# A change to a kernel

A Trainium2 kernel in raw Bass. Each change is traced through the code before it is run; then its result is given, and at the end why.

## The inputs

From the reference program:

~~~python
D_MODEL = 1024
BATCH = 1
SEQ = 512
DEPTH = 2
DEC_BATCH = 8
DEC_SEQ = 8
PAST_LEN = 4096
PAGE_SIZE = 128
N_META = 16
N_MIXERS = 2
SC_WIDTH = 3
CF_WIDTH = 31
D_SC = D_MODEL
D_CF = D_MODEL
N_GROUPS = 4
EXPERTS_PER_GROUP = 8
N_EXPERTS = N_GROUPS * EXPERTS_PER_GROUP
TOP_K = 2
D_EXPERT = D_MODEL // 4
ALPHA = float((2 * DEPTH) ** 0.25)
BETA = float((8 * DEPTH) ** -0.25)
N_A = (DEPTH + 1) // 2
N_B = DEPTH // 2
LN_EPS = 1e-5
kernel_name = "hybrid_shortconv_conformer_hmoe_step"
_drawn_inputs = setup_inputs
def setup_inputs(seed: int = 0) -> dict:
    key = jax.random.key(seed)
    ks = jax.random.split(key, 32)
    f32 = jnp.float32
    nrm = lambda k, shape, s: jax.random.normal(k, shape, f32) * s
    d, F = D_MODEL, D_EXPERT
    return {
        "x_prompt": nrm(ks[0], (BATCH, SEQ, d), 1.0),
        "x_sample": nrm(ks[1], (DEC_BATCH, DEC_SEQ, d), 1.0),
        "state_conv_a": nrm(ks[2], (N_A, DEC_BATCH, SC_WIDTH - 1, D_SC), 1.0),
        "state_conv_b": nrm(ks[3], (N_B, DEC_BATCH, CF_WIDTH - 1, D_CF), 1.0),
        "meta_tokens": nrm(ks[4], (N_META, d), 1.0),
        "sc_w_in": nrm(ks[5], (N_A, d, 3 * D_SC), d ** -0.5),
        "sc_conv_w": nrm(ks[6], (N_A, SC_WIDTH, D_SC), SC_WIDTH ** -0.5),
        "sc_w_out": nrm(ks[7], (N_A, D_SC, d), BETA * D_SC ** -0.5),
        "cf_w_pw1": nrm(ks[8], (N_B, d, 2 * D_CF), d ** -0.5),
        "cf_b_pw1": nrm(ks[9], (N_B, 2 * D_CF), 0.02),
        "cf_conv_w": nrm(ks[10], (N_B, CF_WIDTH, D_CF), CF_WIDTH ** -0.5),
        "cf_conv_b": nrm(ks[11], (N_B, D_CF), 0.02),
        "cf_ln_g": 1.0 + nrm(ks[12], (N_B, D_CF), 0.02),
        "cf_ln_b": nrm(ks[13], (N_B, D_CF), 0.02),
        "cf_w_pw2": nrm(ks[14], (N_B, D_CF, d), BETA * D_CF ** -0.5),
        "cf_b_pw2": nrm(ks[15], (N_B, d), 0.02),
        "ln1_g": 1.0 + nrm(ks[16], (DEPTH, d), 0.02),
        "ln1_b": nrm(ks[17], (DEPTH, d), 0.02),
        "ln2_g": 1.0 + nrm(ks[18], (DEPTH, d), 0.02),
        "ln2_b": nrm(ks[19], (DEPTH, d), 0.02),
        "rt_group_w": nrm(ks[20], (DEPTH, d, N_GROUPS), d ** -0.5),
        "rt_group_b": nrm(ks[21], (DEPTH, N_GROUPS), 0.01),
        "rt_expert_w": nrm(ks[22], (DEPTH, d, N_EXPERTS), d ** -0.5),
        "rt_expert_b": nrm(ks[23], (DEPTH, N_EXPERTS), 0.01),
        "moe_w_gate": nrm(ks[24], (DEPTH, N_EXPERTS, d, F), d ** -0.5),
        "moe_w_up": nrm(ks[25], (DEPTH, N_EXPERTS, d, F), d ** -0.5),
        "moe_w_down": nrm(ks[26], (DEPTH, N_EXPERTS, F, d), BETA * F ** -0.5),
    }
def setup_inputs(seed=0):
    import zlib
    import numpy as np
    out = dict(_drawn_inputs(seed))
    spreads = {}
    factors = {'cf_conv_b': 5.497,
     'cf_ln_g': 17.641,
     'cf_ln_b': 37.373,
     'cf_b_pw2': 16.217,
     'rt_group_b': 114.414,
     'rt_expert_b': 6.693}
    for name, (base, spread) in spreads.items():
        noise = np.random.default_rng([zlib.crc32(name.encode()), seed]).standard_normal(out[name].shape)
        drawn = base * np.exp(spread * noise) if base else spread * noise
        out[name] = __import__('jax').numpy.asarray(drawn.astype(out[name].dtype))
    for name, factor in factors.items():
        out[name] = (out[name] * factor).astype(out[name].dtype)
    return out
~~~

## The kernel

This version passes the check below. Parts that the changes do not touch are left out, as marked.

~~~python
from contextlib import ExitStack
import concourse.bass as bass
from concourse import mybir
ALU = mybir.AluOpType
ACT = mybir.ActivationFunctionType
F32 = mybir.dt.float32
F32R = mybir.dt.float32r
I32 = mybir.dt.int32
U32 = mybir.dt.uint32
BF16 = mybir.dt.bfloat16
AX = mybir.AxisListType.X
P = 128
# ... lines 13 to 15 left out
def build_decoder_step(nc, x_prompt, x_sample, state_a, state_b, meta, sc_w_in, sc_conv_w, sc_w_out,
# ... lines 17 to 20 left out
    NS, DS, _ = x_sample.shape
    META = meta.shape[0]
    DEPTH, E, _, F = w_gate.shape
# ... lines 24 to 28 left out
    T = NP + NS * DS
    NT = -(-T // P)
# ... lines 31 to 42 left out
    R = P // 2
    TILES = (PAIRS - E) // R + E
    NDUO = -(-TILES // 2)
    CAP = -(-T // R)
# ... lines 47 to 53 left out
    SLOTS = 5
    EARLY = SLOTS
# ... lines 56 to 59 left out
    with ExitStack() as ctx:
        def sb(name, shape, dt=F32):
            return ctx.enter_context(nc.sbuf_tensor(name, shape, dt))
        def sem(name):
            return ctx.enter_context(nc.semaphore(name))
        ps = ctx.enter_context(nc.psum_tensor("ps", [P, 8, BANK], F32))
        B_TURN, B_RANK, B_LOGIT = 6, 4, 5
# ... lines 67 to 87 left out
        WORK = 4656
        ARENA = 2 * C * T + 4 * KC * P + WORK
# ... lines 90 to 97 left out
        work = arena[:, ARENA - WORK:ARENA]
        lnp = sb("lnp", [P, 2, D])
        hist_a = sb("hist_a", [P, C, NS * HA])
        NV = KA * C + 2 * C + 3 * C + 2 * DEPTH * C
        cvec = sb("cvec", [P, NV + KB * C])
        rw = sb("rw", [P, DEPTH, C, G + E])
        rb = sb("rb", [P, DEPTH, G + E])
        ones16 = sb("ones16", [P, P], BF16)
        before16 = sb("before16", [P, P], BF16)
        pick16 = sb("pick16", [P, NT, E], BF16)
        ident = sb("ident", [P, P])
        keep_h = sb("keep_h", [P, P])
        ident4 = sb("ident4", [P, R // 2])
        ones = sb("ones", [P, P])
        eps = sb("eps", [P, 1])
        iota_p = sb("iota_p", [P, 2])
        iota_m = sb("iota_m", [P, EG])
        valid = sb("valid", [P, NT])
        fold = sb("fold", [P, DEPTH, 2, G + E])
        logit = sb("logit", [P, NT, G + E])
        r_small = sb("r_small", [P, 24, NT])
        r_g = sb("r_g", [P, 3, NT, G])
        r_goh = sb("r_goh", [P, NT, G])
        pick = sb("pick", [P, 2, NT, E])
        gates = sb("gates", [P, 2, NT])
        posf = sb("posf", [P, 2, NT])
# ... lines 124 to 132 stand in the diff
        evens = sb("evens", [P, NDUO])
        tab = sb("tab", [1, T_LAST + 2], I32)
        iota_n = sb("iota_n", [P, P])
        blank = sb("blank", [P, 1])
        ids = sb("ids", [P, 2, NT])
        id_parts = sb("id_parts", [P, 2, 2 * NT])
        posh = sb("posh", [P, 2, 2 * NT], U32)
        poshf = sb("poshf", [P, 2, 2 * NT])
        idt = sb("idt", [P, NDUO])
        yidx = sb("yidx", [P, NDUO], U32)
        xidx = sb("xidx", [P, NDUO], U32)
        now = sb("now", [P, 2], U32)
        spare = sb("spare", [P, 1])
        bn = sb("bn", [P, NT, 2, 6])
        mv = sb("mv", [P, NT, 2])
        sd = sb("sd", [P, NT, 2])
        u_in = [work[:, i * LA:(i + 1) * LA] for i in range(2)]
        c_sb = [work[:, 2 * LA + i * T:2 * LA + (i + 1) * T] for i in range(2)]
        acc_a = work[:, 2 * LA + 2 * T:2 * LA + 2 * T + LA - HA]
        hT = arena[:, 0:C * T].rearrange("p (c t) -> p c t", c=C)
        NG, WN = T // DS, HB + DS
        NPG = NP // DS
        assert NP % DS == 0 and HALF % DS == 0 and NG - NPG == NS
        at = C * T
        windows = [arena[:, at + i * NG * WN:at + (i + 1) * NG * WN].rearrange("p (g w) -> p g w", w=WN) for i in range(2)]
        squares = [arena[:, j * T:(j + 1) * T] for j in range(C)]
# ... lines 159 to 187 left out
        SUMMED = [3, 0, 1, 2, 4, 5, 6, 7]
# ... lines 189 to 192 left out
        xT = work[:, 2 * D:3 * D].rearrange("p (k n) -> p k n", n=P)
# ... lines 194 to 200 left out
        FK = F // P
        UNIT = 2 * 2 * F
        assert FK * D == 2 * UNIT and C == 8 and FK == 2
        NCH = C // 2
        at = 0
        w_gu = arena[:, at:at + 2 * NCH * UNIT].rearrange("p (x c n) -> p x c n", x=2, c=NCH)
        at += 2 * NCH * UNIT
        w_dn = arena[:, at:at + 2 * FK * D].rearrange("p (x k n) -> p x k n", x=2, k=FK)
        at += 2 * FK * D
        x_rows, xT_e, y_rows = [arena[:, at + i * D:at + (i + 1) * D] for i in range(3)]
        at += 3 * D
        silu_sb, hid, hidT = [arena[:, at + i * F:at + (i + 1) * F] for i in range(3)]
        assert at + 3 * F <= ARENA
        xT_e = xT_e.rearrange("p (k n) -> p k n", n=P)
        hidT = hidT.rearrange("p (k n) -> p k n", k=FK)
        tail = ring[:, SHARED * SLOT:SHARED * SLOT + 6 * D]
        picked = [tail[:, 2 * D * b:2 * D * (b + 1)] for b in range(3)] + [work[:, 2 * D * b:2 * D * (b + 1)] for b in range(2)]
        at = C * T
        gate_y = [[arena[:, at + (2 * t + c) * P:at + (1 + 2 * t + c) * P] for c in range(2)] for t in range(NT)]
        assert C * T + 2 * NT * P <= 2 * NCH * UNIT
        def z_bank(t):
            return (4, 0, 2)[t % 3]
        assert len(picked) == NT and C * T + DIAGS * P + C * SB >= 6 * D
        rb_k = pick[:].rearrange("p c t e -> p (c t e)")[:, 0:C * (G + E)].rearrange("p (k g) -> p k g", k=C)
        r_e = work[:, 0:6 * NT * EG].rearrange("p (i t e) -> p i t e", t=NT, e=EG)
# ... lines 226 to 233 stand in the diff
        assert NT * P + 2 * NT * NDUO <= 1536 and 3584 + 2 * NT * NDUO <= WORK
        LOW_IDS = 5
        assert 2 * T + 2 < 1 << (LOW_IDS + 8)
        B_IDS = 3
        vrows = work[0:NV, 0:P]
        KBR = KB * C // 2
        cfrows = [work[0:KBR, P * (1 + i):P * (2 + i)] for i in range(2)]
        harows = work[0:NS * HA, 3 * P:3 * P + D]
        x_dram = nc.dram_tensor("x_rows_dram", (T, D), F32).ap()
        y_dram = nc.dram_tensor("y_rows_dram", (PAIRS, D), F32).ap()
        def sc_tap(k, j): return cvec[:, k * C + j:k * C + j + 1]
        def bias_a(j): return cvec[:, KA * C + j:KA * C + j + 1]
        def bias_g(j): return cvec[:, KA * C + C + j:KA * C + C + j + 1]
        def conv_b(j): return cvec[:, KA * C + 2 * C + j:KA * C + 2 * C + j + 1]
        def cln_g(j): return cvec[:, KA * C + 3 * C + j:KA * C + 3 * C + j + 1]
        def cln_b(j): return cvec[:, KA * C + 4 * C + j:KA * C + 4 * C + j + 1]
        def ln1_col(l, i): return cvec[:, KA * C + (5 + 2 * l + i) * C:KA * C + (6 + 2 * l + i) * C]
        def cf_tap(k, j): return cvec[:, NV + j * KB + k:NV + j * KB + k + 1]
        h_turn = h[:].rearrange("p t (q k) -> p t k q", k=C)
        def seqs(ap, width):
            return ap.rearrange("p (s w) -> p s w", w=width)
        h_loaded = [sem(f"h_loaded{t}") for t in range(NT)]
        rows_loaded = sem("rows_loaded")
        gates_made = sem("gates_made")
        fold_in, fold_done, fold_read = sem("fold_in"), sem("fold_done"), sem("fold_read")
# ... lines 259 to 272 left out
        pe_conv_read = sem("pe_conv_read")
        taps_stored, taps_laid = sem("taps_stored"), sem("taps_laid")
        rows_stored, rows_laid = sem("rows_stored"), [sem(f"rows_laid{b}") for b in range(3)]
        hist_loaded, hist_turned, hist_read = sem("hist_loaded"), sem("hist_turned"), sem("hist_read")
        first_loaded = sem("first_loaded")
        slot_loaded = [sem(f"slot_loaded{i}") for i in range(SLOTS)]
        weights_ready = sem("weights_ready")
        mixer_slots_used = sem("mixer_slots_used")
        h_turned = sem("h_turned")
        hT_act, hT_dve = sem("hT_act"), sem("hT_dve")
        q_done = sem("q_done")
        c_copied, cv_done, a_mixed = sem("c_copied"), sem("cv_done"), sem("a_mixed")
        kept = sem("kept")
        g_done = sem("g_done")
        sig_done, glu_done, spread = sem("sig_done"), sem("glu_done"), sem("spread")
        keep_b = sem("keep_b")
        conv_step, conv_done = sem("conv_step"), sem("conv_done")
        sums_done, centred, squared, mean_squared = sem("sums_done"), sem("centred"), sem("squared"), sem("mean_squared")
        vars_done, var_kept, csd_ready = sem("vars_done"), sem("var_kept"), sem("csd_ready")
        normed, b_mixed = sem("normed"), sem("b_mixed")
        state_turned, state_act, state_out = sem("state_turned"), sem("state_act"), sem("state_out")
        proj_done, z_done = sem("proj_done"), sem("z_done")
        h_scaled = sem("h_scaled")
        h_mul = sem("h_mul")
        var_ready, sd_ready, rstd_ready = sem("var_ready"), sem("sd_ready"), sem("rstd_ready")
        ln_gained, ln_done = sem("ln_gained"), sem("ln_done")
# ... lines 299 to 304 stand in the diff
        pool_step = sem("pool_step")
        L = range(DEPTH)
        x_loaded = [sem(f"x_loaded{l}") for l in L]
        x_turned = [sem(f"x_turned{l}") for l in L]
        xT_ready = [sem(f"xT_ready{l}") for l in L]
        silu_done = [sem(f"silu_done{l}") for l in L]
        hid_done = [sem(f"hid_done{l}") for l in L]
        hid_turned = [sem(f"hid_turned{l}") for l in L]
        hidT_ready = [sem(f"hidT_ready{l}") for l in L]
        gu_ready, gu_used = [[sem(f"{n}{l}") for l in L] for n in ("gu_ready", "gu_used")]
        dn_ready, dn_used = [[sem(f"{n}{l}") for l in L] for n in ("dn_ready", "dn_used")]
        y_copied = [sem(f"y_copied{l}") for l in L]
        y_stored = [sem(f"y_stored{l}") for l in L]
        x_at, y_at = [[sem(f"{n}{l}") for l in L] for n in ("x_at", "y_at")]
        y_fetched = [sem(f"y_fetched{t}") for t in range(NT)]
        alpha_laid, gates_laid, products_over = sem("alpha_laid"), sem("gates_laid"), sem("products_over")
        combined = sem("combined")
        out_stored = sem("out_stored")
        NWIN, NWOUT = C // WIN_BLOCKS, 2
        NPW, NPW2 = -(-C // PW_BLOCKS), 2
        MIX_SLOTS = [NWIN + NWOUT, NPW + NPW2]
        SEQ_MIX = [0, MIX_SLOTS[0] + E]
        SEQ_EXP = [MIX_SLOTS[0], MIX_SLOTS[0] + E + MIX_SLOTS[1]]
        MIX_PLACES = [(0, 1, 2, 0, 1, 2), (0, 2, 0, 1, 2)]
        assert [len(v) for v in MIX_PLACES] == MIX_SLOTS
        def place(n):
# ... lines 331 to 358 left out
        def gu_chunk(rank, c):
            return ring_gu[:, bass.ds(rank % SLOTS, 1), 0:2, c, :].rearrange("p s u (i f) -> p s u i f", i=2)
        def down_chunk(rank, k):
            return ring_dn[:, bass.ds(rank % SLOTS, 1), 2, k, :]
        def as_gu(ap):
            return ap.rearrange("p (o i u f) -> p o u i f", o=1, u=2, i=2)
        def record(engine, s, first=0, n=2):
# ... lines 366 to 380 left out
        def _(sp):
# ... lines 382 to 448 left out
            for layer in L:
                if layer > 0:
                    sp.wait_ge(tab_ready, layer)
                for i in range(MIX_SLOTS[layer] + SLOTS):
# ... lines 453 to 479 left out
                    else:
                        rank = i - MIX_SLOTS[layer]
                        load_expert(layer, rank)
# ... lines 483 to 780 left out
        def _(pool):
            done = [0]
            def step(ins):
                done[0] += 1
                ins.then_inc(pool_step, 1)
                pool.wait_ge(pool_step, done[0])
            step(nc.gpsimd.memset(ident[:], 0.0))
            nc.gpsimd.affine_select(out=ident[:], in_=ident[:], compare_op=ALU.not_equal, fill=1.0, base=0,
                                    pattern=[[-1, P]], channel_multiplier=1).then_inc(consts_made, 1)
            step(nc.gpsimd.memset(before16[:], 1.0))
            nc.gpsimd.affine_select(out=before16[:], in_=before16[:], compare_op=ALU.is_gt, fill=0.0, base=0,
                                    pattern=[[1, P]], channel_multiplier=-1).then_inc(consts_made, 1)
            step(nc.gpsimd.memset(valid[:], 1.0))
            nc.gpsimd.affine_select(out=valid[:], in_=valid[:], compare_op=ALU.is_gt, fill=0.0, base=T,
                                    pattern=[[-P, NT]], channel_multiplier=-1).then_inc(consts_made, 1)
            for dst, base, down in ((iota_m[:], -64, 0), (iota_p[:, 0:1], 0, 1), (iota_p[:, 1:2], 0, R), (iota_n[:], 0, 0),
# ... lines 797 to 799 left out
            for dst, by in ((steps, R), (evens, 2)):
# ... lines 801 to 820 left out
            def split_lo(p):
                for c in range(2):
                    i = 2 * p.index + c
                    pool.wait_ge(w_hi_ready, i + 1)
                    nc.gpsimd.tensor_tensor(w_lo[:, i % 2], raw_chunk(p, c), w_hi[:, i % 2].bitcast(F32),
                                            ALU.subtract).then_inc(w_lo_ready, 1)
# ... lines 827 to 829 left out
            def experts(l):
                x_bound, y_bound = pool.to_reg(T - 1), pool.to_reg(PAIRS - 1)
                def at_column(i, column, s, copied):
                    nc.gpsimd.tensor_copy(now[:, i:i + 1], column[:, bass.ds(s, 1)]).then_inc(copied[l], 1)
                    pool.wait_ge(copied[l], s + 1)
                    nc.gpsimd.tensor_tensor(spare[:], blank[:], blank[:], ALU.subtract)
# ... lines 836 to 857 left out
                for t in range(NT):
                    for c in range(2):
                        nc.gpsimd.tensor_scalar(gate_y[t][c], ident[:], gates[:, c, t:t + 1], None,
# ... lines 861 to 863 left out
            nc.gpsimd.tensor_scalar(keep_h[:], ident[:], ALPHA, None, ALU.mult).then_inc(alpha_laid, 1)
            Q = QUARTER
            step(nc.gpsimd.tensor_tensor(ident4[:], ident[:, 0:Q], ident[:, Q:2 * Q], ALU.add))
            step(nc.gpsimd.tensor_tensor(ident4[:], ident4[:], ident[:, 2 * Q:3 * Q], ALU.add))
            step(nc.gpsimd.tensor_tensor(ident4[:], ident4[:], ident[:, 3 * Q:4 * Q], ALU.add))
# ... lines 869 to 884 left out
            def lay_diags(b):
# ... lines 886 to 890 left out
                nc.gpsimd.tensor_tensor(diags[b][:, 0:n].rearrange("p q (g c) -> p q g c", g=4),
                                        ident4[:].unsqueeze(1).unsqueeze(1).to_broadcast(shape),
                                        taps.unsqueeze(3).to_broadcast(shape), ALU.mult).then_inc(diag_ready, 1)
            for layer in L:
                if layer == 1:
# ... lines 896 to 899 left out
                    for t in range(NT):
                        n = ROWS[t]
                        pool.wait_ge(h_mul, t + 1)
                        nc.gpsimd.tensor_tensor(h[0:n, t, :], h[0:n, t, :], stage[0:n, :], ALU.add).then_inc(h_scaled, 1)
# ... lines 904 to 924 left out
                if layer == 0:
# ... lines 926 to 928 left out
                    for j in range(C):
                        pool.wait_ge(out_hi_ready, C + j + 1)
                        nc.gpsimd.tensor_tensor(out_lo[1][:, j, :], raw[:, j, :], out_hi[1][j][:].bitcast(F32),
                                                ALU.subtract).then_inc(out_lo_ready[1], 1)
                experts(layer)
        @block.tensor
        def _(pe):
            pe.wait_ge(consts_made, 3)
            pe.wait_ge(zeros_made, 1)
            def turn_h(m):
# ... lines 939 to 943 left out
                for k in range(C):
                    last = nc.tensor.transpose(ps[:, turn_bank(m) + k // 4, (k % 4) * P:(k % 4) * P + n],
                                               h_turn[0:n, t, k, :], ident[0:n, 0:n])
                last.then_inc(h_turned, 1)
            def keep_busy(bank, n):
                for _ in range(n):
                    nc.tensor.matmul(ps[:, bank, 0:P], ident[:], ones[:], start=True, stop=True)
# ... lines 951 to 1009 left out
            def turn_z(layer, t, half):
# ... lines 1011 to 1016 left out
                for k in range(KC):
                    at = (half * KC + k) * P
                    last = nc.tensor.transpose(ps[:, B_TURN + half, k * P:k * P + n], h[0:n, t, at:at + P], ident[0:n, 0:n])
# ... lines 1020 to 1031 left out
            def fold_norm(layer):
                pe.wait_ge(fold_in, layer + 1)
                nc.tensor.matmul(ps[:, B_TURN, 0:C * (G + E)], ones[:], rb_k.rearrange("p k g -> p (k g)"), start=True, stop=True)
                nc.tensor.matmul(ps[:, B_TURN + 1, 0:C * (G + E)], ones[:], rw[:, layer].rearrange("p k g -> p (k g)"),
# ... lines 1036 to 1069 left out
                        at = c * D + half * DH
                        last = nc.tensor.matmul(ps[0:n, bank + half, :], gate_y[t][c][0:n, 0:n], picked[t][0:n, at:at + DH],
                                                start=False, stop=(c == 1))
                last.then_inc(combined, 1)
            def combine_all(layer):
                pe.wait_ge(alpha_laid, 1)
                alpha_h(layer, 0)
                alpha_h(layer, 1)
                pe.wait_ge(y_copied[layer], last_duo(pe) + 1)
                alpha_h(layer, 2)
                keep_busy(B_TURN, 18)
                for t in range(NT):
                    if t >= 3:
                        alpha_h(layer, t)
                    combine(layer, t)
                    if layer == 0 and t >= 1:
                        pe.wait_ge(ln_done, NT + t)
                        turn_h(NT + t - 1)
                if layer == 0:
                    keep_busy(2, 14)
                    pe.wait_ge(ln_done, NT + NT)
                    turn_h(2 * NT - 1)
            def rank(layer):
                pe.wait_ge(picks_ready, layer + 1)
                for t in range(NT):
                    for u in range(t + 1):
# ... lines 1096 to 1107 stand in the diff
                last.then_inc(ids_turned, 1)
                pe.wait_ge(cols_ready, layer + 1)
                for i in range(COLS):
                    last = nc.tensor.matmul(ps[0:1, B_LOGIT, i * TAB:(i + 1) * TAB], tcol[:, i:i + 1], ident[:, 0:TAB],
                                            start=True, stop=True)
                last.then_inc(cols_turned, 1)
            def experts(l):
                pe.wait_ge(tab_ready, l + 1)
                last = last_duo(pe)
                def turn_x(s):
                    pe.wait_ge(x_loaded[l], 16 * s + 16)
                    xv = x_rows.rearrange("p (q k) -> p k q", k=C)
                    for k in range(C):
                        last = nc.tensor.transpose(ps[:, B_TURN + k // 4, (k % 4) * P:(k % 4 + 1) * P],
                                                   xv[:, k, :], ident[:])
                    last.then_inc(x_turned[l], 1)
                def gate_up(s, first):
                    pe.wait_ge(xT_ready[l], s + 1)
                    if not first:
                        pe.wait_ge(hid_done[l], s)
                    for c in range(NCH):
                        pe.wait_ge(gu_ready[l], NCH * s + (c + 2))
                        for i in range(2):
                            k = 2 * c + i
                            for x in range(2):
                                own = slice(x * R, (x + 1) * R)
# ... lines 1134 to 1150 left out
                def turn_hid(s):
                    pe.wait_ge(hid_done[l], s + 1)
                    hv = hid.rearrange("p (q k) -> p k q", k=FK)
                    for k in range(FK):
                        last = nc.tensor.transpose(ps[:, B_HIDT, k * P:(k + 1) * P], hv[:, k, :], ident[:])
# ... lines 1156 to 1174 left out
            def turn_rows():
                pe.wait_ge(rows_loaded, 16 * (8 + 2 * DEPTH))
                nc.tensor.transpose(ps[:, B_ROWS, 0:NV], vrows, ident[0:NV, 0:NV])
                for i in range(2):
                    nc.tensor.transpose(ps[:, B_ROWS, NV + i * KBR:NV + (i + 1) * KBR], cfrows[i], ident[0:KBR, 0:KBR])
                for j in range(C):
                    n = NS * HA
                    last = nc.tensor.transpose(ps[:, B_ROWS + 1, j * n:(j + 1) * n], harows[:, j * P:(j + 1) * P], ident[0:n, 0:n])
# ... lines 1183 to 1193 left out
            for j in range(C):
                last = nc.tensor.transpose(ps[0:SA, 4 + j // 4, (j % 4) * P:(j % 4 + 1) * P], keep[:, j, 0:SA], ident[:])
# ... lines 1196 to 1198 left out
            rank(0)
# ... lines 1200 to 1202 left out
            def turn_history(i):
# ... lines 1204 to 1206 left out
                for j in range(C):
                    last = nc.tensor.transpose(ps[:, 6 + j // 4, (j % 4) * NHB:(j % 4 + 1) * NHB],
                                               hb_rows[:, j * P:(j + 1) * P], ident[0:NHB, 0:NHB])
# ... lines 1210 to 1239 left out
            order = SUMMED
            def sum_block(bank, src, first, end):
                for a, own in enumerate(halves_of):
                    last = nc.tensor.matmul(ps[:, bank + a, 0:HALF], ones[:], src[:, own], start=first, stop=end)
                return last
            def sum_values(j):
# ... lines 1246 to 1249 left out
                return sum_block(B_SUM, mixT[:, j, :], j == order[0], j == order[-1])
            def sum_squares(j):
                pe.wait_ge(squared, order.index(j) + 1)
                return sum_block(B_VAR, squares[j], j == order[0], j == order[-1])
            pe.wait_ge(glu_done, C - 1)
            for j in order[:EARLY_SQUARES]:
# ... lines 1256 to 1258 left out
            for j in order[:EARLY_SQUARES]:
                sum_squares(j)
            conv_taps(2)
            for j in (5, 6, 7):
                sums, squared_sums = sum_values(j), sum_squares(j)
            sums.then_inc(sums_done, 1)
# ... lines 1265 to 1267 left out
            for j in range(C):
                last = nc.tensor.transpose(ps[0:SB, 4 + j // 4, (j % 4) * P:(j % 4 + 1) * P], keep[:, j, 0:SB], ident[:])
# ... lines 1270 to 1272 left out
            rank(1)
# ... lines 1274 to 1276 left out
        def _(dve):
            done = [0]
            def step(ins):
                done[0] += 1
                ins.then_inc(step_s, 1)
                dve.wait_ge(step_s, done[0])
            nc.vector.memset(ones[:], 1.0)
            nc.vector.memset(ones16[:], 1.0)
# ... lines 1285 to 1288 left out
            def copy_hT(m):
                t, n = m % NT, ROWS[m % NT]
                dve.wait_ge(hT_act, m + 1)
                for i in range(2):
                    src = ps[:, turn_bank(m) + i, :].rearrange("p (k n) -> p k n", n=P)[:, :, 0:n]
                    at = (slice(None), slice(i * KC, (i + 1) * KC), slice(t * P, t * P + n))
                    last = nc.vector.tensor_tensor(hT_lo[at], src, hT_hi[at].bitcast(F32), ALU.subtract)
# ... lines 1296 to 1305 left out
            def ln_gain(m, halves):
# ... lines 1307 to 1311 left out
                nc.vector.scalar_tensor_tensor(out=x, in0=halves, scalar=mv[0:n, t, 0:1], in1=gain,
                                               op0=ALU.subtract, op1=ALU.mult).then_inc(ln_gained, 1)
# ... lines 1314 to 1317 left out
            def ln_shift(m):
# ... lines 1319 to 1322 left out
                nc.vector.scalar_tensor_tensor(out=x, in0=x, scalar=sd[0:n, t, 1:2], in1=shift,
                                               op0=ALU.mult, op1=ALU.add).then_inc(ln_done, 1)
# ... lines 1325 to 1328 left out
            def read_logits(layer, t):
# ... lines 1330 to 1332 left out
                step(nc.vector.scalar_tensor_tensor(out=own, in0=fold[0:n, layer, 1, :], scalar=mv[0:n, t, 0:1],
                                                    in1=ps[0:n, B_LOGIT, t * w:(t + 1) * w], op0=ALU.mult, op1=ALU.add))
                nc.vector.scalar_tensor_tensor(out=own, in0=own, scalar=sd[0:n, t, 1:2], in1=fold[0:n, layer, 0, :],
                                               op0=ALU.mult, op1=ALU.add).then_inc(logits_read, 1)
            def lay_fold(layer):
                dve.wait_ge(router_loaded, 16 * 4 * DEPTH)
                dve.wait_ge(rows_act, 1)
                gain, shift = [ln1_col(layer, i).unsqueeze(2).to_broadcast([P, C, G + E]) for i in range(2)]
                step(nc.vector.tensor_tensor(rb_k, rw[:, layer], shift, ALU.mult))
                nc.vector.tensor_tensor(rw[:, layer], rw[:, layer], gain, ALU.mult).then_inc(fold_in, 1)
            def read_fold(layer):
                dve.wait_ge(fold_done, layer + 1)
                for i in range(2):
                    src = ps[:, B_TURN + i, 0:C * (G + E)].rearrange("p (k g) -> p g k", k=C)
                    step(nc.vector.tensor_reduce(fold[:, layer, i, :], src, AX, ALU.add))
                nc.vector.tensor_scalar(fold[:, layer, 1, :], fold[:, layer, 1, :], -1.0, None, ALU.mult)
                nc.vector.tensor_tensor(fold[:, layer, 0, :], fold[:, layer, 0, :], rb[:, layer, :], ALU.add).then_inc(fold_read, 1)
                dve.wait_ge(fold_read, layer + 1)
            def split_mix_lo(t, js=slice(0, C), part=0):
                dve.wait_ge(mix_hi_ready, t + part + (t > 0) + 1)
                nc.vector.tensor_tensor(mix_lo[:, js, columns(t)], mixT[:, js, columns(t)], mix_hi[:, js, columns(t)].bitcast(F32),
                                        ALU.subtract).then_inc(mix_lo_ready, 1)
            def mixer_tail(layer):
                def rows(t):
                    return h[0:ROWS[t], t, :].rearrange("p (a c) -> p a c", a=2)
                read_fold(layer)
                for t in range(NT):
                    m, n = NT * 2 * layer + t, ROWS[t]
                    dve.wait_ge(h_scaled, NT * layer + t + 1)
                    for half in range(2):
                        i = 2 * NT * layer + 2 * t + half
                        dve.wait_ge(proj_done, i + 1)
                        x = h[0:n, t, half * DH:(half + 1) * DH]
                        nc.vector.tensor_tensor(x, ps[0:n, 2 * (t % 2) + half, :], x, ALU.add).then_inc(z_done, 1)
                        dve.wait_ge(z_done, i + 1)
                        ins = nc.vector.bn_stats(bn[0:n, t, half, :], x)
                        if layer == 0 and half == 0 and t + 1 < NT:
                            split_mix_lo(t + 1)
                        if half == 0 and t >= 1:
                            dve.wait_ge(z_turned, 2 * NT * layer + 2 * t)
                            ln_gain(m - 1, rows(t - 1))
                            ln_shift(m - 1)
                            read_logits(layer, t - 1)
                    step(ins)
                    aggregate(m)
                    ln_rstd(m)
                dve.wait_ge(z_turned, 2 * NT * (layer + 1))
                ln_gain(m, rows(NT - 1))
                read_logits(layer, NT - 1)
            def over(ap, n):
# ... lines 1383 to 1388 stand in the diff
                step(nc.vector.tensor_scalar(part, whole, LOW_IDS, LOW_IDS, ALU.logical_shift_right, ALU.logical_shift_left))
                step(nc.vector.tensor_copy(id_parts[:, 0], part))
                step(nc.vector.tensor_tensor(id_parts[:, 1], flat, id_parts[:, 0], ALU.subtract))
            def route(layer):
                dve.wait_ge(logits_read, NT * (layer + 1))
                dve.wait_ge(consts_made, 3)
                small = [r_small[:, i, :] for i in range(24)]
                gl = logit[:, :, 0:G]
                gmax, gi, gsum, gp, m1, i1, m2, i2, dm, ex, den, w1 = small[0:12]
                assert small[8] is dm and small[9] is ex
                im_g = iota_m[:, 0:G].unsqueeze(1).to_broadcast([P, NT, G])
                im_e = iota_m[:].unsqueeze(1).to_broadcast([P, NT, EG])
                tt = nc.vector.tensor_tensor
                step(nc.vector.tensor_reduce(gmax, gl, AX, ALU.max))
                tt(r_g[:, 0], gl, over(gmax, G), ALU.subtract).then_inc(exp_in, 1)
                step(tt(r_g[:, 1], gl, over(gmax, G), ALU.is_equal))
                step(tt(r_g[:, 1], r_g[:, 1], im_g, ALU.mult))
                step(nc.vector.tensor_reduce(gi, r_g[:, 1], AX, ALU.min))
                step(tt(r_goh[:], im_g, over(gi, G), ALU.is_equal))
                el = logit[:, :, G:G + E].rearrange("p t (g e) -> p t e g", g=G)
                step(tt(r_pick.rearrange("p t (e g) -> p t e g", g=G), el,
                        r_goh[:].unsqueeze(2).to_broadcast([P, NT, EG, G]), ALU.mult))
                sel, q, oh0, sel2, oh1 = [r_e[:, i] for i in range(5)]
                step(nc.vector.tensor_reduce(sel, r_pick.rearrange("p t (e g) -> p t e g", g=G), AX, ALU.add))
                for src, m, i, oh in ((sel, m1, i1, oh0), (sel2, m2, i2, oh1)):
                    step(nc.vector.tensor_reduce(m, src, AX, ALU.max))
                    step(tt(q, src, over(m, EG), ALU.is_equal))
                    step(tt(q, q, im_e, ALU.mult))
                    step(nc.vector.tensor_reduce(i, q, AX, ALU.min))
                    step(tt(oh, im_e, over(i, EG), ALU.is_equal))
                    if src is sel:
                        step(nc.vector.scalar_tensor_tensor(out=sel2, in0=oh, scalar=-3.0e38, in1=sel,
                                                            op0=ALU.mult, op1=ALU.add))
                tt(dm, m2, m1, ALU.subtract).then_inc(exp_in, 1)
                step(tt(r_goh[:], r_goh[:], over(valid[:], G), ALU.mult))
                for c, oh in ((0, oh0), (1, oh1)):
                    ins = tt(pick[:, c].rearrange("p t (g e) -> p t g e", g=G),
                             r_goh[:].unsqueeze(3).to_broadcast([P, NT, G, EG]),
                             oh.unsqueeze(2).to_broadcast([P, NT, G, EG]), ALU.mult)
                step(ins)
# ... lines 1429 to 1451 stand in the diff
                    step(nc.vector.tensor_reduce(posf[:, c, :], r_pos[:, 1], AX, ALU.add))
                step(nc.vector.tensor_copy(posi[:], posf[:].rearrange("p c t -> p (c t)")))
                nc.vector.tensor_scalar(posh[:, 0], posi[:], P - 1, None, ALU.bitwise_and)
                step(nc.vector.tensor_scalar(posh[:, 1], posi[:], P.bit_length() - 1, 1, ALU.logical_shift_right,
                                             ALU.logical_shift_left))
                step(nc.vector.tensor_copy(poshf[:], posh[:]))
                step(tt(r_here, evens[:].unsqueeze(1).to_broadcast([P, 2 * NT, NDUO]),
# ... lines 1459 to 1473 stand in the diff
                nc.vector.scalar_tensor_tensor(out=tsum[:, 1, :], in0=rank, scalar=at_p, in1=iota_n[:, 0:E],
                                               op0=ALU.is_equal, op1=ALU.mult)
                step(nc.vector.tensor_scalar(number, number, float(E), None, ALU.add))
                nc.vector.scalar_tensor_tensor(out=tsum[:, 2, :], in0=rank, scalar=at_p, in1=number,
                                               op0=ALU.is_equal, op1=ALU.mult)
                step(nc.vector.scalar_tensor_tensor(out=tsum[:, 3, :], in0=rank, scalar=at_p, in1=cnt[:, 1, :],
                                                    op0=ALU.is_le, op1=ALU.mult))
                step(nc.vector.tensor_reduce(tcol[:], tsum[:], AX, ALU.add))
                nc.vector.tensor_scalar(tcol[:, 0:1], tcol[:, 0:1], 1.0, total[:, 1:2], ALU.add, ALU.min)
                nc.vector.tensor_scalar(tcol[:, 2:3], tcol[:, 2:3], float(E), None, ALU.min).then_inc(cols_ready, 1)
                if layer > 0:
                    dve.wait_ge(weights_ready, SEQ_MIX[layer] + 2)
                dve.wait_ge(ids_turned, layer + 1)
                found = ps[:, B_IDS, 0:NDUO]
                step(nc.vector.tensor_scalar(idt[:], found, 0.5, blank[:, 0:1], ALU.is_lt, ALU.mult))
                step(nc.vector.scalar_tensor_tensor(out=yidx[:], in0=found, scalar=-1.0, in1=idt[:], op0=ALU.add, op1=ALU.add))
                nc.vector.tensor_scalar(xidx[:], yidx[:], 1, None, ALU.logical_shift_right).then_inc(ids_ready, 1)
                tiles = total[0:1, 0:1]
                begun, duos = tsum[0:1, 0, 0:NDUO], tsum[0:1, 1, 0:1]
                dve.wait_ge(cols_ready, layer + 1)
                step(nc.vector.tensor_scalar(begun, evens[0:1, :], tiles, None, ALU.is_lt))
                step(nc.vector.tensor_reduce(duos, begun, AX, ALU.add))
                for i in range(2):
                    nc.vector.tensor_scalar(tab[:, T_LAST + i:T_LAST + i + 1], duos, float(i + 1), None, ALU.subtract)
                dve.wait_ge(cols_turned, layer + 1)
                nc.vector.tensor_scalar(tab[:, 0:TAB], ps[0:1, B_LOGIT, 0:TAB], -1.0, None, ALU.add)
# ... lines 1500 to 1502 left out
                step(nc.vector.tensor_reduce(gsum, r_g[:, 2], AX, ALU.add))
                step(nc.vector.reciprocal(gp, gsum))
                step(nc.vector.tensor_scalar(den, ex, 1.0, None, ALU.add))
                step(nc.vector.reciprocal(w1, den))
                step(tt(gates[:, 0, :], gp, w1, ALU.mult))
                tt(gates[:, 1, :], gates[:, 0, :], ex, ALU.mult).then_inc(gates_made, 1)
# ... lines 1509 to 1558 left out
            for j in range(C):
# ... lines 1560 to 1578 left out
                for k in range(1, KA):
                    step(nc.vector.scalar_tensor_tensor(out=acc_a, in0=u[:, k:k + w], scalar=sc_tap(k, j), in1=acc_a,
                                                        op0=ALU.mult, op1=ALU.add))
# ... lines 1582 to 1586 left out
                sampled = work[:, 2 * LA + 2 * T + WA:2 * LA + 2 * T + LA]
# ... lines 1588 to 1593 left out
            for j in range(C):
                dve.wait_ge(out_hi_ready, j + 1)
                nc.vector.tensor_tensor(out_lo[0][:, j, :], raw[:, j, :], out_hi[0][j][:].bitcast(F32),
                                        ALU.subtract).then_inc(out_lo_ready[0], 1)
# ... lines 1598 to 1606 left out
            def gate(j):
# ... lines 1608 to 1620 left out
                for out, in0, in1 in (
# ... lines 1622 to 1624 left out
                    ins = nc.vector.scalar_tensor_tensor(out=out, in0=in0, scalar=bias_a(j), in1=in1,
                                                         op0=ALU.add, op1=ALU.mult)
# ... lines 1627 to 1629 left out
            for j in DVE_CONVS:
                v = window_of[j]
                sums = (seqs(mixT[:, j, :], DS), seqs(odd_taps, DS))
                dve.wait_ge(spread, DVE_CONVS.index(j) + 1)
                for k in range(KB if j != SPLIT else DVE_TAPS):
                    if k in GATES_IN.get(j, {}):
                        gate(GATES_IN[j][k])
                    out, src = sums[k % 2], v[:, :, k:k + DS]
                    if k == 0:
                        ins = nc.vector.tensor_scalar(out, src, cf_tap(k, j), conv_b(j), ALU.mult, ALU.add)
# ... lines 1640 to 1642 left out
                    else:
                        dve.wait_ge(conv_step, taken - 1)
                        ins = nc.vector.scalar_tensor_tensor(out=out, in0=src, scalar=cf_tap(k, j), in1=out,
                                                             op0=ALU.mult, op1=ALU.add)
# ... lines 1647 to 1649 left out
                nc.vector.tensor_tensor(mixT[:, j, :], mixT[:, j, :], odd_taps, ALU.add).then_inc(conv_step, 1)
                taken += 1
                dve.wait_ge(conv_step, taken)
                if j == SPLIT:
                    dve.wait_ge(diag_used, QUADS_BY[2])
                    m = mixT[:, j, :].rearrange("p (a n) -> p a n", a=2)
                    nc.vector.tensor_tensor(m, m, ps[:, 6:8, 0:HALF], ALU.add).then_inc(conv_step, 1)
# ... lines 1657 to 1664 left out
            for a, own in enumerate(halves_of):
                dve.wait_ge(mean_squared, a + 1)
                nc.vector.scalar_tensor_tensor(out=rstd_sb[:, own], in0=ps[:, B_VAR + a, 0:HALF], scalar=1.0 / D,
                                               in1=odd_taps[:, own], op0=ALU.mult, op1=ALU.subtract).then_inc(centred, 1)
# ... lines 1669 to 1671 left out
            for i, (a, own) in enumerate(NORM_PIECES):
                for j in range(C):
                    nc.vector.tensor_tensor(mixT[:, j, own], mixT[:, j, own], mean_sb[:, own], ALU.subtract).then_inc(centred, 1)
# ... lines 1675 to 1706 left out
~~~

## The check

Each version is built for the chip and then run in the instruction-level simulator with its race detector on. The run must end, and the outputs must be finite and agree with the reference within bounds. A version can fail by a data race, a semaphore race, a deadlock, NaN or inf, wrong values, a read of memory that it has not written, or a refusal by the build. The simulator fills memory that was never written with NaN and refuses most reads of bytes that still belong to an earlier tile.

## Change 1, to the kernel above

~~~diff
--- before.py
+++ after.py
@@ -124,9 +124,11 @@
         posi = sb("posi", [P, 2 * NT], U32)
         cnt = sb("cnt", [P, 3, E])
         key = sb("key", [P, E])
+        weight_row, base_row = sb("weight_row", [P, E]), sb("base_row", [P, E])
+        cols = sb("cols", [P, 6])
+        weight_col, base_col, least_col, count_col, tiles_col, key_col = [cols[0:E, i:i + 1] for i in range(6)]
         scratch = sb("scratch", [P, 2])
         order = sb("order", [P, 3, E])
-        excl = sb("excl", [P, 2, E])
         tsum = sb("tsum", [P, COLS, E])
         tcol = sb("tcol", [P, COLS])
         steps = sb("steps", [P, CAP])
@@ -226,8 +228,8 @@
         r_pick = work[:, 512:512 + NT * E].rearrange("p (t e) -> p t e", e=E)
         r_pos = work[:, 1024:1024 + 2 * NT * E].rearrange("p (i t e) -> p i t e", t=NT, e=E)
         r_over = work[:, 1536:1536 + E * CAP].rearrange("p (e i) -> p e i", i=CAP)
-        r_before = work[:, 0:E * E].rearrange("p (e f) -> p e f", f=E)
-        r_ahead = work[:, 2048:2048 + E * E].rearrange("p (e f) -> p e f", f=E)
+        ahead = work[:, 0:3 * E].rearrange("p (i e) -> p i e", e=E)
+        over_col = work[:, 3 * E:3 * E + CAP]
         r_low = nc.alloc_sbuf_tensor_at("r_low", [P, 2 * NT, P], BF16, offset=base + 4 * (ARENA - WORK + 2048))
         r_high = nc.alloc_sbuf_tensor_at("r_high", [P, 2, 2 * NT, NDUO], BF16, offset=base + 4 * (ARENA - WORK + 2048 + NT * P))
         r_here = work[:, 3584:3584 + 2 * NT * NDUO].rearrange("p (i n) -> p i n", n=NDUO)
@@ -299,6 +301,7 @@
         logits_done, logits_read = sem("logits_done"), sem("logits_read")
         exp_in, exp_out = sem("exp_in"), sem("exp_out")
         cols_ready, cols_turned = sem("cols_ready"), sem("cols_turned")
+        ahead_ready, ahead_summed = sem("ahead_ready"), sem("ahead_summed")
         picks_ready, ranked, tab_ready = sem("picks_ready"), sem("ranked"), sem("tab_ready")
         places_ready, ids_turned, ids_ready = sem("places_ready"), sem("ids_turned"), sem("ids_ready")
         step_s = sem("dve_step")
@@ -1096,12 +1099,19 @@
                         nc.tensor.matmul(ps[:, B_RANK, t * E:(t + 1) * E], ones16[:] if u < t else before16[:],
                                          pick16[:, u, :], start=(u == 0), stop=(u == t))
                 for u in range(NT):
+                    nc.tensor.matmul(ps[0:E, B_RANK, (NT + 1) * E:(NT + 1) * E + 1], pick16[:, u, :], ones16[:, 0:1],
+                                     start=(u == 0), stop=(u == NT - 1))
+                for u in range(NT):
                     last = nc.tensor.matmul(ps[:, B_RANK, NT * E:(NT + 1) * E], ones16[:], pick16[:, u, :],
                                             start=(u == 0), stop=(u == NT - 1))
                 last.then_inc(ranked, 1)
-                pe.wait_ge(places_ready, layer + 1)
+                pe.wait_ge(ahead_ready, layer + 1)
+                nc.tensor.matmul(ps[:, B_RANK, (NT + 2) * E:(NT + 5) * E], ones[0:E, :], ahead[0:E].rearrange("p i e -> p (i e)"),
+                                 start=True, stop=True).then_inc(ahead_summed, 1)
                 pe.wait_ge(z_done, 2 * NT * (layer + 1))
                 for i in range(2 * NT):
+                    if i % NT == 0:
+                        pe.wait_ge(places_ready, 2 * layer + i // NT + 1)
                     for part in range(2):
                         last = nc.tensor.matmul(ps[:, B_IDS, 0:NDUO], r_low[:, i, :], r_high[:, part, i, :],
                                                 start=(i == 0 and part == 0), stop=(i == 2 * NT - 1 and part == 1))
@@ -1383,6 +1393,18 @@
                 return ap.unsqueeze(2).to_broadcast([P, NT, n])
             def cut_ids():
                 dve.wait_ge(iota_made, 9)
+                nc.vector.memset(weight_row[:], float(E))
+                nc.vector.memset(base_row[:], 0.0)
+                nc.vector.memset(weight_col, float(E))
+                nc.vector.memset(base_col, 0.0)
+                step(nc.vector.memset(least_col, 0.0))
+                nc.vector.memset(weight_row[:, 0:EARLY], 0.0)
+                nc.vector.memset(base_row[:, 0:EARLY], float(E * 2 * T))
+                nc.vector.memset(weight_col[0:EARLY], 0.0)
+                nc.vector.memset(base_col[0:EARLY], float(E * 2 * T))
+                step(nc.vector.memset(least_col[0:EARLY], 1.0))
+                nc.vector.tensor_tensor(base_row[:], base_row[:], iota_n[:, 0:E], ALU.subtract)
+                step(nc.vector.tensor_tensor(base_col, base_col, iota_p[0:E, 0:1], ALU.subtract))
                 whole, part = posi[:], posh[:, 0]
                 flat = ids[:].rearrange("p c t -> p (c t)")
                 step(nc.vector.tensor_copy(whole, flat))
@@ -1429,23 +1451,29 @@
                 tt(pick16[:], pick[:, 0], pick[:, 1], ALU.add).then_inc(picks_ready, 1)
                 ln_shift(NT * (2 * layer + 1) - 1)
                 dve.wait_ge(ranked, layer + 1)
-                step(nc.vector.tensor_copy(cnt[:, 0, :], ps[:, B_RANK, NT * E:(NT + 1) * E]))
+                counts_row = ps[0:E, B_RANK, NT * E:(NT + 1) * E]
+                counts_col = ps[0:E, B_RANK, (NT + 1) * E:(NT + 1) * E + 1]
+                tt(count_col, counts_col, least_col, ALU.max)
+                nc.vector.scalar_tensor_tensor(out=key_col, in0=counts_col, scalar=32.0, in1=weight_col,
+                                               op0=ALU.min, op1=ALU.mult)
+                step(nc.vector.scalar_tensor_tensor(out=key[0:E], in0=counts_row, scalar=32.0, in1=weight_row[0:E],
+                                                    op0=ALU.min, op1=ALU.mult))
+                nc.vector.tensor_scalar(over_col[0:E], steps[0:E], count_col, None, ALU.is_lt)
+                tt(key_col, key_col, base_col, ALU.add)
+                step(tt(key[0:E], key[0:E], base_row[0:E], ALU.add))
+                nc.vector.tensor_reduce(tiles_col, over_col[0:E], AX, ALU.add)
+                step(nc.vector.tensor_scalar(ahead[0:E, 1], key[0:E], key_col, None, ALU.is_lt))
+                nc.vector.tensor_scalar(ahead[0:E, 0], ahead[0:E, 1], tiles_col, None, ALU.mult)
+                nc.vector.tensor_scalar(ahead[0:E, 2], ident[0:E, 0:E], tiles_col, None, ALU.mult).then_inc(ahead_ready, 1)
                 nc.vector.memset(cnt[:, 2, 0:EARLY], 1.0)
-                nc.vector.tensor_scalar(cnt[:, 2, EARLY:E], cnt[:, 0, EARLY:E], 0.0, None, ALU.is_gt)
-                step(nc.vector.tensor_scalar(cnt[:, 0, 0:EARLY], cnt[:, 0, 0:EARLY], 1.0, None, ALU.max))
-                step(tt(r_over, cnt[:, 0, :].unsqueeze(2).to_broadcast([P, E, CAP]),
-                        steps[:].unsqueeze(1).to_broadcast([P, E, CAP]), ALU.is_gt))
-                nc.vector.tensor_scalar(key[:, 0:EARLY], iota_n[:, 0:EARLY], -1.0, float(E * 2 * T), ALU.mult, ALU.add)
-                step(nc.vector.tensor_scalar(key[:, EARLY:E], cnt[:, 0, EARLY:E], 32.0, float(E), ALU.min, ALU.mult))
-                step(tt(key[:, EARLY:E], key[:, EARLY:E], iota_n[:, EARLY:E], ALU.subtract))
-                nc.vector.tensor_reduce(cnt[:, 1, :], r_over, AX, ALU.add)
-                step(tt(r_before, key[:].unsqueeze(1).to_broadcast([P, E, E]), key[:].unsqueeze(2).to_broadcast([P, E, E]),
-                        ALU.is_gt))
-                step(tt(r_ahead, r_before, cnt[:, 1, :].unsqueeze(1).to_broadcast([P, E, E]), ALU.mult))
-                step(nc.vector.tensor_reduce(excl[:, 0, :], r_ahead, AX, ALU.add))
+                nc.vector.tensor_scalar(cnt[:, 2, EARLY:E], ps[:, B_RANK, NT * E + EARLY:(NT + 1) * E], 0.0, None, ALU.is_gt)
+                dve.wait_ge(ahead_summed, layer + 1)
+                sums = ps[:, B_RANK, (NT + 2) * E:(NT + 5) * E].rearrange("p (i e) -> p i e", i=3)
+                nc.vector.tensor_copy(order[:, 0:2], sums[:, 0:2])
+                step(nc.vector.tensor_copy(cnt[:, 1, :], sums[:, 2]))
                 rankp = ps[:, B_RANK, 0:NT * E].rearrange("p (t e) -> p t e", e=E)
                 step(nc.vector.scalar_tensor_tensor(out=r_pos[:, 0],
-                                                    in0=excl[:, 0, :].unsqueeze(1).to_broadcast([P, NT, E]),
+                                                    in0=order[:, 0, :].unsqueeze(1).to_broadcast([P, NT, E]),
                                                     scalar=float(R), in1=rankp, op0=ALU.mult, op1=ALU.add))
                 for c in range(2):
                     step(tt(r_pos[:, 1], r_pos[:, 0], pick[:, c], ALU.mult))
@@ -1459,15 +1487,15 @@
                         poshf[:, 1].unsqueeze(2).to_broadcast([P, 2 * NT, NDUO]), ALU.is_equal))
                 step(tt(r_high[:], r_here.unsqueeze(1).to_broadcast([P, 2, 2 * NT, NDUO]),
                         id_parts[:].unsqueeze(3).to_broadcast([P, 2, 2 * NT, NDUO]), ALU.mult))
-                tt(r_low[:], iota_n[:].unsqueeze(1).to_broadcast([P, 2 * NT, P]),
-                   poshf[:, 0].unsqueeze(2).to_broadcast([P, 2 * NT, P]), ALU.is_equal).then_inc(places_ready, 1)
+                for i in (0, NT):
+                    tt(r_low[:, i:i + NT, :], iota_n[:].unsqueeze(1).to_broadcast([P, NT, P]),
+                       poshf[:, 0, i:i + NT].unsqueeze(2).to_broadcast([P, NT, P]), ALU.is_equal).then_inc(places_ready, 1)
                 at_p = iota_p[:, 0:1]
                 incl, rank, number = order[:, 0], order[:, 1], order[:, 2]
                 total = scratch[:, 0:2]
-                nc.vector.tensor_reduce(rank, r_before, AX, ALU.add)
                 nc.vector.scalar_tensor_tensor(out=number, in0=cnt[:, 2, :], scalar=-float(E), in1=iota_n[:, 0:E],
                                                op0=ALU.mult, op1=ALU.add)
-                step(tt(incl, excl[:, 0, :], cnt[:, 1, :], ALU.add))
+                step(tt(incl, incl, cnt[:, 1, :], ALU.add))
                 nc.vector.tensor_reduce(total, cnt[:, 1:3], AX, ALU.add)
                 nc.vector.scalar_tensor_tensor(out=tsum[:, 0, :], in0=incl, scalar=at_p, in1=cnt[:, 2, :],
                                                op0=ALU.is_le, op1=ALU.mult)
~~~

### Trace

1. Hunks in order.
 - Allocation: adds `weight_row`, `base_row`, and `cols` [P, 6] with six [32, 1] views. Removes `excl`.
 - Work views: `r_before` and `r_ahead` go. `ahead` = work[0:96] and `over_col` = work[96:106] come.
 - Semaphores: adds `ahead_ready` and `ahead_summed`.
 - PE `rank`: adds a count-column matmul group and an `ahead` sum in bank 4. Splits the `places_ready` wait in two and moves it after the `z_done` wait.
 - `cut_ids`: constant rows and columns are filled.
 - `route`: keys are built on 32 partitions, sums come back from PSUM, and `order[:, 0]` replaces `excl`.
 - `r_low` is made in two halves with two increments. The reduction into `rank` goes.

2. Sizes. T = 16 + 512 + 64 = 592, so NT = 5, with E = 32 and R = 64. CAP = 10, PAIRS = 1184, TILES = 1152 // 64 + 32 = 50, NDUO = 25. In bank 4 the ranks take columns 0 to 159 and the counts row 160 to 191. The count column is 192, and the sums take 224 to 319. All lie below 512. SBUF adds 2·128 + 24 bytes and removes 256, so growth is small.

3. Are the new constants written before use? `cut_ids` waits `iota_made` for 9, fills the whole rows and columns, and the `step` on `least_col` waits. Partitions or columns 0 to 4 are then overwritten, followed by another `step`. The subtractions use `iota_n[:, 0:E]` and `iota_p[0:E, 0:1]`. For e = 2, base = 32·1184 − 2 and weight = 0. For e = 20, base = −20 and weight = 32. The row and column forms agree, and every slice starts at partition 0.

4. Is the count matmul legal? `pick16[:, u, :]` is [128, 32] stationary and `ones16[:, 0:1]` is [128, 1] moving, both bf16. The output is [32, 1] at partition 0. It starts at u = 0 and stops at u = 4. The row group starts only afterwards. Its `start=True` clears bits, not data, by the Trainium skill's PSUM page, so the finished column 192 and ranks survive. `ranked` rises on the last matmul, and TensorE matmuls complete in order.

5. Do the keys match the old ones? Old late key: min(cnt, 32)·32 − e. New: `scalar=32.0 ... ALU.min, ALU.mult` with weight 32, plus base −e. Old early key: 37888 − e. New: 0 + 37888 − e. `ahead[0:E, 1]` on partition f, column e, is key[e] < key[f], the old `r_before` transposed. Summing over 32 partitions with `ones[0:E, :]` gives the rank of e on every partition. The first plane, weighted by `tiles_col`, gives the old exclusive sum. The diagonal plane gives the tile counts. The clamp to 1 sits in `least_col`: 1 for f < 5, 0 after. `steps < count_col` is the old `is_gt` with sides swapped.

6. Same-engine reads of fresh data. `count_col` and `key_col` precede the key row's `step`. `over_col` and the two additions precede the next `step`. `tiles_col` precedes the `step` on `ahead[0:E, 1]`. Planes 0 and 2 then read settled data. `ident` was covered by `dve.wait_ge(consts_made, 3)`. VectorE is a strict FIFO queue, so the increment on plane 2 comes behind plane 0. One VectorE operand at most is in PSUM in each instruction, as `least_col`, `weight_col` and `weight_row` are SBUF.

7. Does work[0:106] hold something live? `r_e` covered work[0:240], and its masks feed `pick`, whose last write is a `step`. The new writes follow `ranked`. PE reads `ahead` before raising `ahead_summed`, which VectorE awaits before going on. Closed.

8. The exchange around bank 4. PE runs `pe.wait_ge(ahead_ready, layer + 1)` and then writes `ps[:, B_RANK, (NT + 2) * E:(NT + 5) * E]`, all 128 partitions of bank 4. VectorE raises `ahead_ready` on plane 2, then issues `memset(cnt[:, 2, 0:EARLY], 1.0)`. It next issues `tensor_scalar(cnt[:, 2, EARLY:E], ps[:, B_RANK, NT * E + EARLY:(NT + 1) * E], ...)`. Only after that comes `dve.wait_ge(ahead_summed, layer + 1)`.
 Is anything ordering that read against the matmul? `ranked` is earlier and orders only the former writes. `ahead_ready` is already given, and PE does not wait for the read. Nothing does.
 The columns are 165 to 191 against 224 to 319, so no bytes are shared. The bank and all four quadrants are shared, however. The Trainium skill's PSUM page counts a TensorE write against a VectorE read in one bank and quadrant as a collision, even with disjoint columns. Between the increment and the read stands one five-element memset, so the overlap is also likely in time. It occurs for layer 0 and layer 1.

9. Did the removed code have this overlap? It copied the counts into `cnt[:, 0]` after `ranked`, and read `rankp` before `places_ready`. PE's next printed work in that stretch was bank 3. The overlap is new.

10. The other bank 4 reads. `counts_row` and `counts_col` are read before `ahead_ready`. `sums` and `rankp` are read after `ahead_summed`, and PE's next matmuls write `B_IDS` = 3. These are ordered.

11. `places_ready`. VectorE raises it twice per layer. Layer 0 waits are 1 at i = 0 and 2 at i = 5. Layer 1 waits are 3 and 4. The halves of `r_low` cover 0 to 4 and 5 to 9, and `r_high` is behind a `step`. No count is short, and PE gives `ahead_summed` before needing `places_ready`, so no cycle appears. Any other waiter on `places_ready` would be in lines left out.

12. `order` and `cnt`. The copy to `order[:, 0:2]` and the stepped copy to `cnt[:, 1]` precede all reads. `incl` is updated in place after `r_pos` has read it and is stepped before `tsum`. `number` is written before that same step. `cnt[:, 0]` has no printed reader left. The values come out as before.

13. Weighing. Arithmetic, counts, shapes and SBUF orders hold. The one fault is the unordered VectorE read of bank 4 beside the TensorE write to bank 4 in step 8, met first in layer 0. What stays uncertain is whether the check judges PSUM by bank or by bytes; by bytes nothing clashes. The bank rule makes it a PSUM conflict, so the forecast is a data race.

Verdict before the run: it fails with a data race (chance of passing: 40 in 100).

### Result

The version failed with a data race.

~~~text
PsumBankConflict: PSUM bank conflict (core 0): PE WRITE(ps) and the earlier DVE READ(ps) both use PSUM bank 4, partitions 0-31, and nothing orders them: the earlier instruction is DVE instruction #236 and engine PE is only synchronized with DVE instructions through #234.
Prior Instruction I-6638 : DVE TensorScalarPtr out=[dt.float32@cnt_set+69:[[96, 128], [1, 27]]] in=[dt.float32@ps_set+2213:[[4096, 128], [1, 27]], 0] op0=AluOpType.is_gt reverse0=False op1=AluOpType.bypass reverse1=False apply_transpose=False is_tensor_scalar_addr=False is_scalar_tensor_tensor=False is_tensor_tensor_scan=False negate_second_output=False 
Current Instruction I-4639 :  PE Matmult wait:S[ahead_ready]>=1 out=[dt.float32@ps_set+2272:[[4096, 128], [1, 96]]] in=[dt.float32@arena_set+11520:[[16176, 32], [1, 96]], dt.float32@ones_set:[[128, 32], [1, 128]]] start_tensor_calc=True stop_tensor_calc=True tile_size=(32, 128) tile_position=(0, 0)  update:S[ahead_summed]++1
~~~

## Trying a fix

Step 8 already found it. PE's `ahead` sum writes `ps_set+2272`, bank 4 column 224; DVE #236 reads `ps_set+2213`, column 165. `ahead_ready` rises on #234, with the `memset` as #235 between. A repair can put that read before the increment.

~~~diff
--- before.py
+++ after.py
@@ -1464,8 +1464,8 @@
                 nc.vector.tensor_reduce(tiles_col, over_col[0:E], AX, ALU.add)
                 step(nc.vector.tensor_scalar(ahead[0:E, 1], key[0:E], key_col, None, ALU.is_lt))
+                nc.vector.memset(cnt[:, 2, 0:EARLY], 1.0)
+                nc.vector.tensor_scalar(cnt[:, 2, EARLY:E], ps[:, B_RANK, NT * E + EARLY:(NT + 1) * E], 0.0, None, ALU.is_gt)
                 nc.vector.tensor_scalar(ahead[0:E, 0], ahead[0:E, 1], tiles_col, None, ALU.mult)
                 nc.vector.tensor_scalar(ahead[0:E, 2], ident[0:E, 0:E], tiles_col, None, ALU.mult).then_inc(ahead_ready, 1)
-                nc.vector.memset(cnt[:, 2, 0:EARLY], 1.0)
-                nc.vector.tensor_scalar(cnt[:, 2, EARLY:E], ps[:, B_RANK, NT * E + EARLY:(NT + 1) * E], 0.0, None, ALU.is_gt)
                 dve.wait_ge(ahead_summed, layer + 1)
                 sums = ps[:, B_RANK, (NT + 2) * E:(NT + 5) * E].rearrange("p (i e) -> p i e", i=3)
~~~

Both `cnt[:, 2]` writes, and with them the bank 4 read, now precede the instruction that raises `ahead_ready`, so PE's wait covers them in both layers. The later bank 4 reads follow `ahead_summed`. No count, operand or allocation changes, and `cnt[:, 2]` is read only after later steps. The remaining risk is a second fault that the first one hid, such as a left-out waiter on `places_ready` or another user of `work`; it looks small. Chance of passing: 88 in 100.

The patched version passed the check.

The pass confirms that the read placed ahead of the increment is ordered before PE's write; the patched version was not run on a chip. The patch cures the fault and keeps the whole change. It gives up only the chance for PE to start the `ahead` sum while DVE still runs the `memset` and the read. No other printed read of bank 4 lies between `ahead_ready` and `ahead_summed`.

## Why change 1 failed

Engines must be kept apart in PSUM by bank and quadrant, not by address, as the message and the Trainium skill's PSUM page have it. Before the change PE had no printed bank 4 write between `ranked` and the end of the reads in `route`.

On a chip. The skill reports a TensorE write against a VectorE read in one bank and quadrant as `PSUM_COLLISION`, with mostly wrong data read, disjoint columns included. Whether the two overlap in time in this kernel is not run.

The trace in hindsight. The forecast was right, and step 8 decided it. Its remark that overlap is "likely in time" is a guess that no run shows. The doubt in step 13, bank or bytes, is settled: the checker judges by bank. Step 11 leaves open waiters in left-out lines; the patched version passed, so none of them fails the check. The sizes 592, 50 and 25 rest partly on left-out definitions.

To carry over. When a change adds an access to a PSUM bank by TensorE, VectorE or ScalarE, check that a semaphore orders it against every access by another of these engines to that bank and quadrant, read or write, even where the columns are disjoint. An access issued after the increment is not covered by the wait on it.
